# A change to a kernel

A Trainium2 kernel in Tile. Each change is traced through the code before it is run; then its result is given, and at the end why.

## The inputs

From the reference program:

~~~python
D_MODEL = 1024
BATCH = 1
SEQ = 256
DEPTH = 2
HEAD_DIM = 64
A_HEADS = 8
A_KV_HEADS = 2
A_GROUP = A_HEADS // A_KV_HEADS
A_WINDOW = 128
A_BLOCK = 128
A_BAND_BLOCKS = 3
B_HEADS = 8
GRID_W = 64
B_MAX_ROWS = 8
B_WIN_C = 16
B_QBLOCK_C = 16
B_KBAND_C = 32
FFN_HIDDEN = -(-8 * D_MODEL // (3 * 256)) * 256
ROPE_THETA = 10000.0
EPS = 1e-6
NEG = -1e30
A_Q_W = A_HEADS * HEAD_DIM
A_KV_W = A_KV_HEADS * HEAD_DIM
B_W = B_HEADS * HEAD_DIM
IN_WIDTHS = [A_Q_W, A_KV_W, A_KV_W, B_W, B_W, B_W, D_MODEL, D_MODEL]
IN_COLS = sum(IN_WIDTHS)
IN_SPLITS = np.cumsum(IN_WIDTHS)[:-1].tolist()
N_HEADS_A = 8
HEAD_DIM_A = 64
D_A = N_HEADS_A * HEAD_DIM_A
ATTN_PATTERNS = ((128, 1), (512, 4), (2048, 16))
ATTN_BLOCK = 128
NUM_BUCKETS = 32
MAX_DISTANCE = 2048
N_HEADS_M = 4
HEAD_DIM_M = 128
D_M = N_HEADS_M * HEAD_DIM_M
CONV_K = 4
MLSTM_CHUNK = 128
P_IN = 3 * D_A + 2 * D_M
D_FF = 2816
N_EXPERTS = 8
TOP_K = 2
D_FF_E = 3584
N_DENSE = (DEPTH + 1) // 2
N_MOE = DEPTH // 2
def setup_inputs(seed=0):
    out = dict(first_inputs(seed))
    for name, value in second_inputs(seed + 1).items():
        if name != "x":
            out[name + "_2"] = value
    return out
def setup_inputs(seed=0):
    import zlib
    import numpy as np
    out = dict(_drawn_inputs(seed))
    spreads = {}
    factors = {'attn_norm_g': 7.415,
     'q_norm_a': 8.0,
     'k_norm_a': 8.0,
     'sink_a': 8.0,
     'q_norm_b': 8.0,
     'k_norm_b': 8.0,
     'rel_bias_b': 2.836,
     'rel_bias_2': 3.507,
     'b_gate_2': 8.0,
     'conv_b_2': 8.0,
     'm_norm_g_2': 25.453,
     'router_b_2': 8.0}
    for name, (base, spread) in spreads.items():
        noise = np.random.default_rng([zlib.crc32(name.encode()), seed]).standard_normal(out[name].shape)
        drawn = base * np.exp(spread * noise) if base else spread * noise
        out[name] = __import__('jax').numpy.asarray(drawn.astype(out[name].dtype))
    for name, factor in factors.items():
        out[name] = (out[name] * factor).astype(out[name].dtype)
    return out
~~~

## The kernel

This version passes the check below. Parts that the changes do not touch are left out, as marked.

~~~python
import contextlib
import math
import numpy as np
import concourse.bass as bass
import concourse.tile as tile
from concourse import mybir
F32 = mybir.dt.float32
F32R = mybir.dt.float32r
I32 = mybir.dt.int32
AF = mybir.ActivationFunctionType
ALU = mybir.AluOpType
AX = mybir.AxisListType
S, D, NL, FF, FE, NE = 256, 1024, 2, 2816, 3584, 8
NEG = -1e30
ALPHA = (2.0 * NL) ** 0.25
TWO_PI = 2.0 * math.pi
MAGIC = 12582912.0
_BUFS = {
    "raw": 4, "wh": 5, "wl": 5, "s2": 24, "bc": 2, "tiny": 40, "mm": 4, "ax": 4,
    "gqb": 2, "hg": 2, "ropeg": 4, "taps": 2, "wif": 2, "bif": 2, "stats": 2, "rms": 4,
}
_AHEAD = 3
_WAIT = {"h": 3, "y": 2, "a": 0, "q": 4, "k": 3, "b": 2, "s0": 1, "s1": 1, "s2": 2, "s3": 2, "o": 1, "mix": 3, "u": 3, "x": 2, "n0": 2, "n1": 1}
_WAIT.update({f"m{i}": 1 for i in range(15)})
_WAIT.update({"q": 5, "s3": 3, "n0": 3, "m0": 0, "m2": 2})
_PAIRS = 3
_BESIDE = 1
_POOL = 2
_EVERY = 10
_EXTRA = ["0", "1", "2", "s2"]
_GROUPS = 1
_COLS = {}
def _constants():
    p = np.arange(128)
    cols = {}
    cols["ident"] = np.eye(128)
    cols["inv"] = np.tile((10000.0 ** (-np.arange(32, dtype=np.float64) / 32))[None, :], (128, 1))
    key = np.arange(S)[None, :]
    far = np.where(np.abs(key[:, :128] + 128 - p[:, None]) <= 128, 0.0, NEG)
    cols["mask"] = np.concatenate([far.T, np.zeros((128, 128)), far], axis=1)
    low = p[None, :] <= p[:, None]
    cols["cmask"] = np.where(low, 0.0, NEG)
    cols["cmaskT"] = np.where(low.T, 0.0, NEG)
    cols["upper"] = (p[:, None] <= p[None, :]).astype(float)
    cols["supper"] = (p[:, None] < p[None, :]).astype(float)
    cols["ones"] = np.ones((128, 128))
    cols["iota"] = np.tile(p[None, :] + 1.0, (128, 1))
    cols["rev8"] = np.tile((8.0 - np.arange(8))[None, :], (128, 1))
    at = 0
    for k, v in cols.items():
        cols[k] = v.astype(np.float32)
        _COLS[k] = (at, at + v.shape[1])
        at += v.shape[1]
    return np.ascontiguousarray(np.concatenate(list(cols.values()), axis=1))
_CST = _constants()
def _multiplicity():
    p = np.arange(128)[:, None]
    dist = np.concatenate([p - np.arange(128)[None, :], p + 128 - np.arange(256)[None, :]], axis=1)
    c = (
        ((dist >= 0) & (dist <= 128)).astype(int)
        + ((dist >= 0) & (dist <= 512) & (dist % 4 == 0))
        + ((dist >= 0) & (dist <= 2048) & (dist % 16 == 0))
    )
    return np.where(c > 0, np.log(np.maximum(c, 1)), NEG).astype(np.float32)
class _Nothing:
    shape = (128, 1)
    def __getattr__(self, name):
        return self
    def __call__(self, *a, **k):
        return self
    def __getitem__(self, i):
        return self
    def __enter__(self):
        return self
    def __exit__(self, *a):
        return None
    def __gt__(self, o):
        return self
class Weights:
    def __init__(self):
        self.pieces, self.parts = [], []
        self.size = {}
    def add(self, blocks, w, e):
        name = "wpre" if e is None else "wexp"
        per, sub = 2048 // w, 1024 // w
        for i in range(0, len(blocks), per):
            part = blocks[i : i + per]
            n = len(part)
            key = (name, e)
            at = self.size.get(key, 0)
            self.size[key] = at + 128 * n * w
            for j in range(0, n, sub):
                self.parts.append((len(self.pieces), j, min(sub, n - j)))
            self.pieces.append((name, e, at, n, w, part))
class Stream:
    def __init__(self, k, order, e=None):
        self.k, self.order, self.e = k, order, e
        self.used = self.split = self.loaded = self.over = 0
        self.raw, self.ready = {}, {}
        self.to_pool = 0
        self.done = -1
        self.slots, last, used = [], {}, {}
        ring, many = ["raw"] * _BUFS["raw"], {"raw": _BUFS["raw"], "s2": _GROUPS}
        wide = e is None
        for i, piece in enumerate(order.pieces):
            if wide and piece[0] == "wexp":
                ring, wide = _EXTRA + ring, False
            if i == len(order.pieces) - 12:
                ring = [a for a in ring if a != "bc"]
            a = ring.pop(0)
            ring.append(a)
            used[a] = used.get(a, -1) + 1
            slot = a, used[a] % many.get(a, 1)
            self.slots.append((a, last.get(slot, -1)))
            last[slot] = i
    def room(self, a, n, w):
        k = self.k
        if a == "raw":
            return [k.tl(k.ring, "raw", [128, n, w])], n
        if a == "bc":
            return [k.row(1024).rearrange("p (n w) -> p n w", w=w) for _ in range(2)], 1024 // w
        if a == "s2":
            return [k.s2(1, 512) for _ in range(n)], 1
        at = 2048 * int(a)
        return [k.wide[:, at : at + n * w].rearrange("p (n w) -> p n w", w=w)], n
    def load(self, upto):
        k = self.k
        while self.loaded < len(self.order.pieces) and (self.loaded < upto or self.slots[self.loaded][1] <= self.done):
            name, e, at, n, w, _ = self.order.pieces[self.loaded]
            size = 128 * n * w
            a = self.slots[self.loaded][0]
            if name == "wpre":
                src = k.io[name][at : at + size].rearrange("(p n c) -> p n c", p=128, n=n)
            else:
                e = self.e if e < 0 else e
                src = k.io[name][bass.ds(e, 1), at : at + size].rearrange("o (p n c) -> (o p) n c", p=128, n=n)
            tiles, per = self.room(a, n, w)
            for i, raw in enumerate(tiles):
                k.nc.sync.dma_start(raw, src[:, per * i : per * i + per])
            self.raw[self.loaded] = tiles, per
            self.loaded += 1
    def ahead(self, upto):
        k = self.k
        nc = k.nc
        parts = self.order.parts
        while self.split < min(upto, len(parts)):
            p, j, m = parts[self.split]
            e = self.order.pieces[p][1]
            self.load(p + 1)
            (tiles, per), w = self.raw[p], self.order.pieces[p][4]
            wh = k.tl(k.ring, "wh", [128, m, w], F32R)
            wl = k.tl(k.ring, "wl", [128, m, w], F32R)
            engine = nc.gpsimd if self.to_pool > 0 or e is not None and self.split % _EVERY == 0 else nc.vector
            self.to_pool -= 1
            step = min(m, per)
            for i in range(0, m, step):
                h, l = wh[:, i : i + step], wl[:, i : i + step]
                raw = tiles[(j + i) // per][:, (j + i) % per : (j + i) % per + step]
                nc.scalar.copy(h, raw)
                engine.tensor_tensor(l, raw, h.bitcast(F32), op=ALU.subtract)
            self.ready[self.split] = [(wh[:, i], wl[:, i]) for i in range(m)]
            self.split += 1
            if self.split == len(parts) or parts[self.split][0] != p:
                del self.raw[p]
                self.done = p
                self.load(0)
    def next(self):
        self.used += 1
        self.ahead(max(self.used, min(self.used + _AHEAD, self.over + _BUFS["wh"])))
        return self.ready.pop(self.used - 1)
    def release(self):
        self.over += 1
        self.ahead(min(self.used + _AHEAD, self.over + _BUFS["wh"]))
class Transposed:
    def __init__(self, k, make):
        self.k, self.make = k, make
        self.tiles = None
        self.gens, self.r, self.rh = {}, [None, None], [None, None]
    def parts(self):
        if self.tiles is None:
            k = self.k
            self.tiles = [k.tl(k.keep, tag, [128, 8, S], F32R) for tag in ("xTh", "xTl")]
        return self.tiles
    def feed(self, t, n):
        self.gens[t, n] = None
        self.gens[t, n] = self.k.go(self.make(t, n, self))
    def cut(self, t, n, src):
        hi, lo = (a[:, 4 * n : 4 * n + 4, 128 * t : 128 * t + 128] for a in self.parts())
        self.k.split_T(lambda i: src[:, 128 * i : 128 * i + 128], 4, hi, lo)
    def all(self):
        self.k.finish(*self.gens.values())
    def __call__(self, t, k):
        self.k.finish(self.gens[t, k // 4])
        hi, lo = self.parts()
        return hi[:, k, 128 * t : 128 * t + 128], lo[:, k, 128 * t : 128 * t + 128]
class Kernel:
    def __init__(self, tc, io, upto="all", orders=None):
        self.tc, self.nc, self.io = tc, tc.nc, io
        self.upto = upto
        self.dry = orders is None
        self.orders = [Weights(), Weights()] if orders is None else orders
        self.order = self.orders[0]
        self.stream = None if self.dry else Stream(self, self.order)
        self.uid = 0
        self.ev = 0
        self.side = []
    def tl(self, pool, tag, shape, dt=F32):
        self.uid += 1
        if self.dry:
            return _Nothing()
        return pool.tile(list(shape), dt, tag=tag, name=f"{tag}_{self.uid}", bufs=_BUFS.get(tag, 1))
    def s2(self, *shape, dt=F32):
        return self.tl(self.work, "s2", [128, *shape], dt)
    def row(self, *shape):
        return self.tl(self.work, "bc", [128, *shape])
    def tiny(self, *shape):
        return self.tl(self.small, "tiny", [128, *shape])
    def ax(self, *shape):
        return self.tl(self.psum, "ax", [128, *shape])
    def mm(self, *shape):
        return self.tl(self.psum, "mm", [128, *shape])
    def c(self, name):
        a, b = _COLS[name]
        return self.cst[:, a:b]
    def bcast_row(self, dst, src, queue=None):
        (queue or self.nc.gpsimd).dma_start(dst, src.partition_broadcast(128))
    def go(self, gen):
        self.side.append(gen)
        self.step(gen)
        return gen
    def step(self, gen):
        try:
            next(gen)
        except StopIteration:
            self.side.remove(gen)
    def tick(self):
        for g in list(self.side):
            if g in self.side:
                self.step(g)
    def wait(self, name):
        for _ in range(_WAIT[name]):
            yield
    def until(self, *gens):
        while any(g in self.side for g in gens):
            yield
    def finish(self, *gens):
        for g in gens:
            while g in self.side:
                self.tick()
    def begin(self, blocks, w=512, e=None):
        if self.dry:
            self.order.add(blocks, w, e)
    def parts(self, n, w=512):
        sub = 1024 // w
        for j in range(0, n, sub):
            m = min(sub, n - j)
            yield j, ([(_Nothing(), _Nothing())] * m if self.dry else self.stream.next())
    def used(self):
        if not self.dry:
            self.stream.release()
    def mac(self, out, x, w, first, last):
        nc = self.nc
        (xh, xl), (wh, wl) = x, w
        nc.tensor.matmul(out, xh, wh, start=first, stop=False)
        nc.tensor.matmul(out, xh, wl, start=False, stop=False)
        nc.tensor.matmul(out, xl, wh, start=False, stop=last)
    def project(self, lhs, nk, cols, done, k0=0, w=512, outer=0):
        self.begin([(128 * (k0 + k), cols) for k in range(nk)], w)
        sub = 1024 // w
        out = [None, None]
        def part(t, j, blocks):
            if out[t] is None:
                out[t] = self.mm(w)
            for i, b in enumerate(blocks):
                k = j + i
                self.mac(out[t], lhs(t, k), b, k == 0, k == nk - 1)
            if j + len(blocks) == nk:
                done(t, out[t])
            self.tick()
        it = list(range(0, nk, sub))
        inner = len(it) - outer
        gen = self.parts(nk, w)
        for _ in range(inner):
            j, blocks = next(gen)
            for t in range(2):
                part(t, j, blocks)
            self.used()
        rest = list(gen)
        for t in range(2):
            for j, blocks in rest:
                part(t, j, blocks)
                if t:
                    self.used()
    def project_T(self, xT, arr, l, c0, done):
        nc = self.nc
        self.begin([(128 * k, [(arr, (l,), c0, 512)]) for k in range(8)])
# ... lines 297 to 299 left out
        for j, blocks in self.parts(8):
# ... lines 301 to 313 left out
            self.used()
    def evac(self, dst, src):
        nc = self.nc
        self.ev += 1
        if self.ev % 2:
            nc.scalar.copy(dst, src)
        else:
            nc.vector.tensor_copy(dst, src)
    def rstd(self, ss, shape, scale, eps):
        nc = self.nc
        r = self.tiny(*shape)
        nc.gpsimd.tensor_scalar(r, ss, scale, eps, op0=ALU.mult, op1=ALU.add)
        mh = self.mhalf
        nc.gpsimd.tensor_tensor(r, r, mh.to_broadcast([128, *shape]), op=ALU.pow)
        return r
    def split_T(self, src, n, hi, lo, scale=None):
        nc = self.nc
        ps = self.ax(n, 128)
        for i in range(n):
            nc.tensor.transpose(ps[:, i], src(i), self.c("ident"))
        if scale is None:
            nc.scalar.copy(hi, ps)
            nc.vector.tensor_tensor(lo, ps, hi.bitcast(F32), op=ALU.subtract)
        else:
            nc.scalar.activation(hi, ps, AF.Copy, scale=scale)
            nc.vector.scalar_tensor_tensor(lo, ps, scale, hi.bitcast(F32), op0=ALU.mult, op1=ALU.subtract)
    def to_T(self, src, n, dst):
        nc = self.nc
        ps = self.ax(n, 128)
        for i in range(n):
            nc.tensor.transpose(ps[:, i], src(i), self.c("ident"))
        self.evac(dst, ps)
    def plain(self, t, n, xT):
        z = slice(512 * n, 512 * n + 512)
        yield
        xT.cut(t, n, self.x[t][:, z])
# ... lines 350 to 369 left out
    def normed(self, g, b, also=None):
        st = [self.tiny(2, 6) for _ in range(2)]
        def f(t, n, xT):
            nc = self.nc
            V = nc.vector
            x = self.x[t]
            V.bn_stats(st[t][:, n], x[:, 512 * n : 512 * n + 512])
            if n == 0:
                yield from self.until_set(xT.gens, (t, 1))
                yield from self.until(xT.gens[t, 1])
                return
            mv = self.tiny(2)
            V.bn_aggr(mv, st[t])
            r = self.rstd(mv[:, 1:2], (1,), 1.0, 1e-5)
            if t == 0 and not self.dry:
                self.stream.to_pool = _POOL
            Z = [slice(512 * i, 512 * i + 512) for i in range(2)]
            for z in Z:
                V.scalar_tensor_tensor(x[:, z], x[:, z], mv[:, 0:1], g[:, z], op0=ALU.subtract, op1=ALU.mult)
            for z in Z:
                V.scalar_tensor_tensor(x[:, z], x[:, z], r, b[:, z], op0=ALU.mult, op1=ALU.add)
            for i in range(2):
                yield from self.wait("n1" if i else "n0")
                xT.cut(t, i, x[:, Z[i]])
            if also is not None:
                also(t)
        return f
    def until_set(self, d, key):
        while key not in d:
            yield
    def rope_tables(self):
        nc = self.nc
        pos = self.tiny(2)
        V = nc.gpsimd
        V.tensor_copy(pos, self.pos)
        ang, n, nh, nl, t0 = [self.s2(2, 32) for _ in range(5)]
        def less(a, v):
            V.tensor_scalar(t0, a, v, None, op0=ALU.mult)
            V.tensor_tensor(ang, ang, t0, op=ALU.subtract)
# ... lines 409 to 415 left out
        rest, parts = TWO_PI, []
# ... lines 417 to 442 left out
    def rope_gains(self, g, scale):
        V = self.nc.vector
        gc = self.tl(self.small, "ropeg", [128, 2, 64])
        gs = self.tl(self.small, "ropeg", [128, 2, 64])
        for half in range(2):
            a = slice(32 * half, 32 * half + 32)
            b = slice(32 - 32 * half, 64 - 32 * half)
            ga = g[:, None, a].to_broadcast([128, 2, 32])
            gb = g[:, None, b].to_broadcast([128, 2, 32])
            V.scalar_tensor_tensor(gc[:, :, a], self.cos, scale, ga, op0=ALU.mult, op1=ALU.mult)
            V.scalar_tensor_tensor(gs[:, :, a], self.sin if half else self.nsin, scale, gb, op0=ALU.mult, op1=ALU.mult)
        return gc, gs
# ... lines 455 to 468 left out
    def rope(self, qn, nh, gains, t, out):
        V = self.nc.vector
        gc, gs = gains
        sw = self.s2(nh, 64)
        V.tensor_tensor(
            sw.rearrange("p h (two d) -> p h two d", two=2),
            qn.rearrange("p h (two d) -> p h two d", two=2)[:, :, ::-1, :],
            gs[:, t].rearrange("p (two d) -> p two d", two=2)[:, None].to_broadcast([128, nh, 2, 32]),
            op=ALU.mult,
        )
        V.tensor_tensor(qn, qn, gc[:, t, None].to_broadcast([128, nh, 64]), op=ALU.mult)
        V.tensor_tensor(out, qn, sw, op=ALU.add)
    def softmax_pair(self, t, h0, q, k, v, bias, nk, sink, o):
        nc = self.nc
        V = nc.vector
        nt = nk // 128
        ps = self.ax(2, nk)
        P = self.s2(2, nk)
        for i in range(2):
            for kt in range(nt):
                nc.tensor.matmul(ps[:, i, 128 * kt : 128 * kt + 128], q(t, h0 + 2 * i), k(h0 + 2 * i, kt), start=True, stop=True)
        yield from self.wait("s0")
        mx, nm, den = self.tiny(2), self.tiny(2), self.tiny(2)
        for i in range(2):
# ... lines 493 to 498 left out
        V.tensor_scalar(nm, mx, -1.0, None, op0=ALU.mult)
        yield from self.wait("s1")
        for i in range(2):
            nc.scalar.activation(P[:, i], P[:, i], AF.Exp, bias=nm[:, i : i + 1], accum_out=den[:, i : i + 1])
# ... lines 503 to 510 left out
        PT = P.rearrange("p a (b c) -> p (a b) c", c=128)
        for i in range(2 * nt):
            nc.tensor.transpose(pt[:, i], PT[:, i], self.c("ident"))
        self.evac(PT, pt)
        yield from self.wait("s3")
        po = ps[:, 0, 0:128].rearrange("p (a b) -> p a b", a=2)
        for i in range(2):
# ... lines 518 to 524 left out
        live = []
# ... lines 526 to 546 left out
    def heads_out(self, o, y, t):
        y[t] = None
        yield from self.wait("o")
        hi, lo = self.s2(4, 128, dt=F32R), self.s2(4, 128, dt=F32R)
        f = o.rearrange("p h d -> p (h d)")
        self.split_T(lambda i: f[:, 128 * i : 128 * i + 128], 4, hi, lo)
        y[t] = hi, lo
    def ffn(self, xT, gate_up, down, first, nxt):
        nc = self.nc
        (ga, gi, g0), (ua, ui, u0) = gate_up
        da, di = down
        x = self.x
        done = 0
        nj = FF // 256
        for seg in (6, 5):
            uT = {}
            def hidden(j, t, ps):
                u = self.s2(2, 256)
                if xT.r[t] is None:
                    nc.scalar.activation(u[:, 0], ps[:, 0:256], AF.Silu)
                    nc.vector.tensor_tensor(u[:, 1], ps[:, 256:512], u[:, 0], op=ALU.mult)
                else:
                    nc.scalar.activation(u[:, 0], ps[:, 0:256], AF.Silu, scale=xT.r[t])
                    nc.vector.scalar_tensor_tensor(u[:, 1], ps[:, 256:512], xT.r[t], u[:, 0], op0=ALU.mult, op1=ALU.mult)
                yield from self.wait("u")
                d = self.s2(4, 128, dt=F32R)
                self.split_T(lambda i: u[:, 1, 128 * i : 128 * i + 128], 2, d[:, 0:2], d[:, 2:4])
                uT[j, t] = d
            gens = {}
            def start(j):
                return lambda t, ps: gens.__setitem__((j, t), self.go(hidden(j, t, ps)))
            for j in range(done, done + seg):
                cols = [(ga, gi, g0 + 256 * j, 256), (ua, ui, u0 + 256 * j, 256)]
                self.project(xT, 8, cols, start(j), outer=4 if j == 0 else 0)
            def lhs(t, k):
                j = done + k // 2
                self.finish(gens[j, t])
                d = uT[j, t]
                return d[:, k % 2], d[:, 2 + k % 2]
            last = done + seg == nj
            for n in range(2):
                def add(t, ps):
                    xs = x[t][:, 512 * n : 512 * n + 512]
                    if done == 0 and first != 1.0:
                        nc.vector.scalar_tensor_tensor(xs, xs, first, ps, op0=ALU.mult, op1=ALU.add)
                    else:
                        nc.vector.tensor_tensor(xs, xs, ps, op=ALU.add)
                    if last:
                        nxt.feed(t, n)
                self.project(lhs, 2 * seg, [(da, di, 512 * n, 512)], add, k0=2 * done, outer=4 if last and n else 0)
            done += seg
    def branches(self, G, which, l):
        V = self.nc.vector
        for br, (wait, y, arr, side) in enumerate(which):
            def lhs(t, k):
                self.finish(wait)
                return y[t][0][:, k], y[t][1][:, k]
            for n in range(2):
                def gated(t, ps):
                    z = D * side + 512 * n
                    g = G[t][:, z : z + 512]
                    V.scalar_tensor_tensor(g, g, 1.0, ps, op0=ALU.add, op1=ALU.mult)
                    if br:
                        V.tensor_tensor(G[t][:, 512 * n : 512 * n + 512], G[t][:, 512 * n : 512 * n + 512], G[t][:, D + 512 * n : D + 512 * n + 512], op=ALU.add)
                        self.mixed[t, n] = self.go(self.mix(G, t, n))
                self.project(lhs, 4, [(arr, (l,), 512 * n, 512)], gated, outer=2 if br else 0)
    def mix(self, G, t, n):
        yield from self.wait("mix")
        hi, lo = self.s2(4, 128, dt=F32R), self.s2(4, 128, dt=F32R)
        self.split_T(lambda i: G[t][:, 512 * n + 128 * i : 512 * n + 128 * i + 128], 4, hi, lo, scale=0.5)
        self.mixed_T[t, n] = hi, lo
    def mixed_lhs(self, t, k):
        self.finish(self.mixed[t, k // 4])
        hi, lo = self.mixed_T[t, k // 4]
        return hi[:, k % 4], lo[:, k % 4]
    def heads_g(self, l):
        hg = self.tl(self.small, "hg", [128, 264])
        self.bcast_row(hg, self.io["heads_g"][l])
        return hg
    def first_block(self, l, xT, nxt, heads):
        nc = self.nc
        V = nc.vector
# ... lines 629 to 637 left out
        G = [self.tl(self.keep, f"gate{t}", [128, 2 * D]) for t in range(2)]
        W = lambda c0, n: [("w_in", (l,), c0, n)]
# ... lines 640 to 657 left out
        def prep_k(t, ps):
            V.tensor_scalar(va[:, t], ps[:, 128:256], xT.r[t], None, op0=ALU.mult)
            kn = yield from self.head_norm(ps[:, 0:128], 2, xT.r[t])
            yield
            kd = self.s2(2, 2, 64)
            self.rope(kn, 2, gains["k"], t, kd[:, :, 0])
            V.tensor_copy(kd[:, :, 1], kd[:, :, 0])
            yield from self.wait("k")
            f = kd.rearrange("p h two d -> p h (two d)")
            self.to_T(lambda i: f[:, i], 2, kT[:, :, 128 * t : 128 * t + 128])
        later = lambda f: lambda t, ps: prep.append(self.go(f(t, ps)))
        def keep_v(t, ps):
            vb[t] = self.s2(512)
            V.tensor_scalar(vb[t], ps, xT.r[t], None, op0=ALU.mult)
        vb = {}
        self.project(xT, 8, W(1792, 512), keep_v, outer=4)
        self.project(xT, 8, W(0, 512), later(prep_q))
        self.project(xT, 8, W(512, 256), later(prep_k), w=256)
        ya, yb = {}, {}
        pa = list(prep)
        A = self.go(self.attention(
# ... lines 679 to 685 left out
        def prep_b(dst, gain):
            def f(t, ps):
                qn = yield from self.head_norm(ps, 8, xT.r[t])
                V.tensor_tensor(qn, qn, gain[:, None].to_broadcast([128, 8, 64]), op=ALU.mult)
                yield from self.wait("b")
                d = self.s2(4, 128)
                r = qn.rearrange("p h d -> p (h d)")
                self.to_T(lambda i: r[:, 128 * i : 128 * i + 128], 4, d)
                dst[t] = d
            return f
        self.project(xT, 8, W(768, 512), later(prep_b(qT2, gqb)))
        self.project(xT, 8, W(1280, 512), later(prep_b(kT2, gkb)))
        B = self.go(self.attention(
# ... lines 699 to 705 left out
            def tanh(t, ps):
                nc.scalar.activation(G[t][:, 512 * j : 512 * j + 512], ps, AF.Tanh, scale=xT.rh[t])
# ... lines 708 to 712 left out
        xT = Transposed(self, self.scaled(g))
        for n in range(2):
            def add(t, ps):
                xs = x[t][:, 512 * n : 512 * n + 512]
                V.tensor_tensor(xs, xs, ps, op=ALU.add)
                xT.feed(t, n)
            self.project(self.mixed_lhs, 8, [("w_out", (l,), 512 * n, 512)], add, outer=4 if n else 0)
        self.ffn(xT, (("w_gate", (l,), 0), ("w_up", (l,), 0)), ("w_down", (l,)), 1.0, nxt)
    def log_sigmoid(self, f, shape):
        nc = self.nc
        V = nc.vector
# ... lines 724 to 743 left out
    def conv(self, ps, taps, h, xx, wait):
        nc = self.nc
        V = nc.vector
# ... lines 747 to 756 left out
    def mlstm(self, l, deps, xx, thz, mg, bif, wif, out):
        nc = self.nc
        V, T = nc.vector, nc.tensor
# ... lines 760 to 805 left out
        ps = self.ax(4, 128)
# ... lines 807 to 809 left out
        nc.scalar.activation(kt, ps, AF.Copy, scale=0.5 * sc)
        lf = yield from self.log_sigmoid(gf, (2, 4))
        ps = self.ax(3, 4)
# ... lines 813 to 820 left out
        C = None
        for t in range(2):
            z = slice(128 * t, 128 * t + 128)
            mx = self.tiny(4)
            A, W = self.s2(4, 128), self.s2(4, 128)
# ... lines 826 to 862 left out
            if t == 0:
                V.tensor_tensor(kt, kt, A[:, :, 127:128].to_broadcast([128, 4, 128]), op=ALU.mult)
                yield from self.wait("m11")
                C = vv[:, 3]
# ... lines 867 to 900 left out
            out[t] = hi, lo
    def ln_rows(self, l, i):
        g, b = self.row(D), self.row(D)
        self.bcast_row(g, self.io["ln_g"][l, i])
        self.bcast_row(b, self.io["ln_b"][l, i])
        return g, b
    def second_block(self, l, xT):
        nc, io = self.nc, self.io
        V = nc.vector
# ... lines 910 to 925 left out
        G = [self.tl(self.keep, f"gate{t}", [128, 2 * D]) for t in range(2)]
        xx, thz, convs = {}, {}, []
        def conv(c, ps):
            for i in range(2):
                convs.append(self.go(self.conv(ps[:, i], taps[:, c + i], c + i, xx, None)))
        def tanh_z(t, ps):
            thz[t] = self.s2(512)
            nc.scalar.activation(thz[t], ps, AF.Tanh, scale=0.5)
# ... lines 934 to 936 left out
        M = self.go(self.mlstm(l, convs, xx, thz, mg, bif, wif, ym))
        qT, kT, va = {}, {}, {}
        def keep(dst, scale):
            def f(c, ps):
                d = self.s2(2, S)
                nc.scalar.activation(d, ps, AF.Copy, scale=scale)
                dst[c // 2] = d
            return f
        def keep_v(t, ps):
            va[t] = self.s2(512)
            self.evac(va[t], ps)
        self.project_T(xT, "w_in_2", l, 0, keep(qT, 0.125))
        self.project_T(xT, "w_in_2", l, 512, keep(kT, 1.0))
        self.project(xT, 8, [("w_in_2", (l,), 1024, 512)], keep_v)
        half = lambda h: slice(64 * (h % 2), 64 * (h % 2) + 64)
        pair = lambda h: (h // 4, h // 2 % 2)
        A = self.go(self.attention(
# ... lines 954 to 963 left out
                def gate(t, ps):
                    g = G[t][:, D * n + 512 * j : D * n + 512 * j + 512]
                    V.tensor_tensor(g, ps, bg[:, 512 * j : 512 * j + 512], op=ALU.add)
                    nc.scalar.activation(g, g, AF.Tanh, scale=0.5)
                self.project(xT, 8, [("w_gate_2", (l,), D * n + 512 * j, 512)], gate)
        if l % 2:
            self.load_router()
        self.mixed, self.mixed_T = {}, {}
        self.branches(G, ((M, ym, "w_br_m_2", 1), (A, ya, "w_br_a_2", 0)), l)
        g, b = self.ln_rows(l, 0)
        xT = Transposed(self, self.normed(g, b, None if l % 2 == 0 else self.split_x))
        for n in range(2):
            def add(t, ps):
                xs = x[t][:, 512 * n : 512 * n + 512]
                V.scalar_tensor_tensor(xs, xs, ALPHA, ps, op0=ALU.mult, op1=ALU.add)
                xT.feed(t, n)
            self.project(self.mixed_lhs, 8, [("w_o_2", (l,), 512 * n, 512)], add, outer=4 if n else 0)
        g, b = self.ln_rows(l, 1)
        if l % 2 == 0:
            nxt = Transposed(self, self.normed(g, b))
            self.ffn(xT, (("ffn_w13_2", (l // 2,), 0), ("ffn_w13_2", (l // 2,), FF)), ("ffn_w2_2", (l // 2,)), ALPHA, nxt)
            return nxt
        if self.upto == "pre":
            xT.all()
            for t in range(2):
                nc.sync.dma_start(io["out"][128 * t : 128 * t + 128], x[t])
            return
        self.moe(xT)
        self.last_norm(g, b)
    def last_norm(self, g, b):
        nc = self.nc
        V = nc.vector
        st, mv, r, m = [], [], [], []
        for t in range(2):
            st.append(self.tiny(2, 6))
            mv.append(self.tiny(2))
            for n in range(2):
                V.bn_stats(st[t][:, n], self.x[t][:, 512 * n : 512 * n + 512])
            V.bn_aggr(mv[t], st[t])
            r.append(self.rstd(mv[t][:, 1:2], (1,), 1.0, 1e-5))
        for t in range(2):
            for n in range(2):
                z = slice(512 * n, 512 * n + 512)
                x = self.x[t][:, z]
                V.scalar_tensor_tensor(x, x, mv[t][:, 0:1], g[:, z], op0=ALU.subtract, op1=ALU.mult)
                V.scalar_tensor_tensor(x, x, r[t], b[:, z], op0=ALU.mult, op1=ALU.add)
            nc.sync.dma_start(self.io["out"][128 * t : 128 * t + 128], self.x[t])
    def load_router(self):
        nc, io = self.nc, self.io
        V = nc.vector
        rw = self.s2(8, 8)
        nc.gpsimd.dma_start(rw, io["router_w"])
        rs = self.tl(self.small, "r_w", [128, 8, 16], F32R)
        nc.scalar.copy(rs[:, :, 0:8], rw)
        V.tensor_tensor(rs[:, :, 8:16], rw, rs[:, :, 0:8].bitcast(F32), op=ALU.subtract)
        rb = self.tl(self.small, "r_b", [128, 8])
        self.bcast_row(rb, io["router_b"])
        self.router = rs, rb
    def split_x(self, t):
        nc = self.nc
        if t == 0:
            self.xh = self.tl(self.keep, "gate0", [128, 2, D], F32R)
            self.xl = self.tl(self.keep, "gate1", [128, 2, D], F32R)
        nc.scalar.copy(self.xh[:, t], self.x[t])
        nc.vector.tensor_tensor(self.xl[:, t], self.x[t], self.xh[:, t].bitcast(F32), op=ALU.subtract)
    def route(self, xT):
        nc, io = self.nc, self.io
        V, T = nc.vector, nc.tensor
        x = self.x
        rs, rb = self.router
        L = self.tiny(2, 8)
        for t in range(2):
            ps = self.ax(16)
            for k in range(8):
                xh, xl = xT(t, k)
                T.matmul(ps, xh, rs[:, k], start=k == 0, stop=False)
                T.matmul(ps, xl, rs[:, k], start=False, stop=k == 7)
            V.tensor_tensor(L[:, t], ps[:, 0:8], rb, op=ALU.add)
            V.tensor_tensor(L[:, t], L[:, t], ps[:, 8:16], op=ALU.add)
        bc = [128, 2, 8]
        rev = self.c("rev8")[:, None].to_broadcast(bc)
        def top(L):
            v, at, oh = self.tiny(2), self.tiny(2), self.tiny(2, 8)
            V.reduce_max(v, L, axis=AX.X)
            V.tensor_tensor(oh, L, v[:, :, None].to_broadcast(bc), op=ALU.is_equal)
            V.tensor_tensor(oh, oh, rev, op=ALU.mult)
            V.reduce_max(at, oh, axis=AX.X)
            V.tensor_tensor(oh, oh, at[:, :, None].to_broadcast(bc), op=ALU.is_equal)
            return v, oh
        v1, o1 = top(L)
        V.scalar_tensor_tensor(L, o1, -3e38, L, op0=ALU.mult, op1=ALU.add)
        v2, o2 = top(L)
        e, w = self.tiny(2), self.tiny(2)
        V.tensor_tensor(e, v2, v1, op=ALU.subtract)
        nc.scalar.activation(e, e, AF.Exp)
        V.tensor_scalar(w, e, 1.0, None, op0=ALU.add)
        V.reciprocal(w, w)
        V.tensor_tensor(e, e, w, op=ALU.mult)
        keep = lambda n: self.tl(self.small, n, [128, 2, 8])
        gate, sel, key = keep("r_gate"), keep("r_sel"), keep("r_key")
        V.tensor_tensor(sel, o1, o2, op=ALU.add)
        V.tensor_tensor(o1, o1, w[:, :, None].to_broadcast(bc), op=ALU.mult)
        V.tensor_tensor(o2, o2, e[:, :, None].to_broadcast(bc), op=ALU.mult)
        V.tensor_tensor(gate, o1, o2, op=ALU.add)
        ps = self.ax(3, 8)
        T.matmul(ps[:, 0], self.c("supper"), sel[:, 0], start=True, stop=True)
        T.matmul(ps[:, 1], self.c("ones"), sel[:, 0], start=True, stop=False)
        T.matmul(ps[:, 1], self.c("supper"), sel[:, 1], start=False, stop=True)
        V.scalar_tensor_tensor(key, ps[:, 0:2], 1.0, sel, op0=ALU.add, op1=ALU.mult)
        self.gate, self.key = gate, key
        ps = self.ax(8)
        T.matmul(ps, self.c("ones"), sel[:, 0], start=True, stop=False)
        T.matmul(ps, self.c("ones"), sel[:, 1], start=False, stop=True)
        most = self.tiny(1)
        V.reduce_max(most, ps, axis=AX.X)
        self.most = self.tl(self.small, "r_most", [128, 1], I32)
        V.tensor_copy(self.most, most)
        for t in range(2):
            V.tensor_scalar(x[t], x[t], ALPHA, None, op0=ALU.mult)
    def gather(self, key, side, got):
        nc = self.nc
        V, T = nc.vector, nc.tensor
        oh = self.s2(4, 128, dt=F32R)
        for t in range(2):
            V.tensor_scalar(oh[:, t], self.c("iota"), key[:, t], None, op0=ALU.is_equal)
        yield
        ps = self.ax(2, 128)
        for t in range(2):
            T.transpose(ps[:, t], oh[:, t].bitcast(F32), self.c("ident"))
        nc.scalar.copy(oh[:, 2:4], ps)
        both = self.tl(self.keep, ("xTh", "xTl")[side], [128, 2, 8, 128], F32R)
        for c0 in range(0, 8, 4):
            for i, src in enumerate((self.xh, self.xl)):
                yield
                ps = self.ax(4, 128)
                for c in range(4):
                    for t in range(2):
                        z = slice(128 * (c0 + c), 128 * (c0 + c) + 128)
                        T.matmul(ps[:, c], src[:, t, z], oh[:, t], start=t == 0, stop=t == 1)
                self.evac(both[:, i, c0 : c0 + 4], ps)
        parts = [both[:, 0], both[:, 1]]
        got += [oh, *parts]
    def expert(self, e, got, gate, between):
        nc = self.nc
        V, T = nc.vector, nc.tensor
        gen, parts = got
        self.finish(gen)
        oh, xh, xl = (_Nothing(),) * 3 if self.dry else parts
        hT, gens = {}, {}
        def hidden(j, ps):
            u = self.s2(2, 256)
            nc.scalar.activation(u[:, 0], ps[:, 0:256], AF.Silu)
            V.tensor_tensor(u[:, 1], ps[:, 256:512], u[:, 0], op=ALU.mult)
            yield from self.wait("h")
            d = self.s2(4, 128, dt=F32R)
            self.split_T(lambda i: u[:, 1, 128 * i : 128 * i + 128], 2, d[:, 0:2], d[:, 2:4])
            hT[j] = d
        def scatter(n, ps):
            yh, yl = self.s2(512, dt=F32R), self.s2(512, dt=F32R)
            nc.scalar.copy(yh, ps)
            V.tensor_tensor(yl, ps, yh.bitcast(F32), op=ALU.subtract)
            yield from self.wait("y")
            for t in range(2):
                ps = self.ax(512)
                T.matmul(ps, oh[:, 2 + t], yh, start=True, stop=False)
                T.matmul(ps, oh[:, 2 + t], yl, start=False, stop=True)
                xs = self.x[t][:, 512 * n : 512 * n + 512]
                V.scalar_tensor_tensor(xs, ps, gate[:, t], xs, op0=ALU.mult, op1=ALU.add)
                yield
        nj = FE // 256
        nxt = None
        for j in range(nj):
            if j == nj - 3:
                nxt = between()
            self.begin([(128 * k, [("exp_w13_2", (0,), 256 * j, 256), ("exp_w13_2", (0,), FE + 256 * j, 256)]) for k in range(8)], e=e)
            ps = self.mm(512)
            for k0, blocks in self.parts(8):
                for i, b in enumerate(blocks):
                    k = k0 + i
                    self.mac(ps, (xh[:, k], xl[:, k]), b, k == 0, k == 7)
                if k == 7:
                    gens[j] = self.go(hidden(j, ps))
                self.tick()
                self.used()
        nk = FE // 128
        for n in range(2):
            self.begin([(128 * k, [("exp_w2_2", (0,), 512 * n, 512)]) for k in range(nk)], e=e)
            ps = self.mm(512)
            for k0, blocks in self.parts(nk):
                for i, b in enumerate(blocks):
                    k = k0 + i
                    self.finish(gens[k // 2])
                    d = hT[k // 2]
                    self.mac(ps, (d[:, k % 2], d[:, 2 + k % 2]), b, k == 0, k == nk - 1)
                if k == nk - 1:
                    last = self.go(scatter(n, ps))
                self.tick()
                self.used()
        return nxt, last
    def moe(self, xT):
        nc, tc = self.nc, self.tc
        V = nc.vector
        self.route(xT)
        col = lambda a, e: a[:, :, e : e + 1]
        def gather(e):
            got = []
            return self.go(self.gather(col(self.key, e), e % 2, got)), got
        got = gather(0)
        for e in range(NE):
            got, last = self.expert(e, got, col(self.gate, e), lambda: gather(e + 1) if e + 1 < NE else None)
        self.finish(last)
        n = nc.values_load(self.most[0:1, 0:1], min_val=0, max_val=S)
        with tc.If(n > 128):
            V.tensor_scalar(self.key, self.key, -128.0, None, op0=ALU.add)
            with tc.For_i(0, NE) as e, self.again(e):
                got = []
                gen = self.go(self.gather(col(self.key, 0), 0, got))
                _, last = self.expert(-1, (gen, got), col(self.gate, 0), lambda: None)
                self.finish(last)
                for a in (self.key, self.gate):
                    spare = self.tiny(2, 8)
                    V.tensor_copy(spare, a)
                    V.tensor_copy(a[:, :, 0:7], spare[:, :, 1:8])
    @contextlib.contextmanager
    def again(self, e):
        before = self.order, self.stream
        self.order = self.orders[1]
        self.stream = None if self.dry else Stream(self, self.order, e)
        yield
        self.order, self.stream = before
    def run(self):
        nc, tc, io = self.nc, self.tc, self.io
        with tc.tile_pool(name="keep", bufs=1) as self.keep, tc.tile_pool(name="ring", bufs=1) as self.ring, \
             tc.tile_pool(name="work", bufs=1) as self.work, tc.tile_pool(name="small", bufs=1) as self.small, \
             tc.tile_pool(name="psum", bufs=4, space=bass.MemoryType.PSUM) as self.psum, tc.manual_schedule():
            self.pos = self.tl(self.small, "posi", [128, 2], I32)
            nc.gpsimd.dma_start(self.pos, io["pos"])
            heads = self.heads_g(0)
            self.x = [self.tl(self.keep, f"x{t}", [128, D]) for t in range(2)]
# ... lines 1203 to 1208 left out
            nc.sync.dma_start(self.x[1], io["x"][128:256])
            if not self.dry:
                self.stream.load(2)
            nc.sync.dma_start(self.cst[:, 160:], io["cst"][:, 160:])
            if not self.dry:
                self.stream.load(_BUFS["raw"])
            self.mhalf = self.tl(self.small, "mhalf", [128, 1])
            nc.gpsimd.memset(self.mhalf, -0.5)
            xT = Transposed(self, self.scaled(g))
            for n in range(2):
                for t in range(2):
                    xT.feed(t, n)
            xT.all()
            self.tables = self.go(self.rope_tables())
            for l in range(NL):
# ... lines 1224 to 1233 left out
                if self.upto == f"a{l}":
                    xT.all()
                    for t in range(2):
                        nc.sync.dma_start(io["out"][128 * t : 128 * t + 128], self.x[t])
# ... lines 1238 to 1241 left out
def _bias_b(rb):
# ... lines 1243 to 1251 left out
    at = np.where(valid, dr * rb.shape[3] + np.clip(dc, 0, 30), n)
    flat = np.concatenate([rb.reshape(2, 8, n), np.full((2, 8, 1), NEG, np.float32)], axis=2)
    got = flat[:, :, at]
    return np.ascontiguousarray(got.transpose(0, 2, 1, 3, 4)).reshape(2, 128, 8 * 6 * 64)
def _bias_d(rb):
    p = np.arange(128)[:, None]
    dist = np.concatenate([p - np.arange(128)[None, :], p + 128 - np.arange(256)[None, :]], axis=1)
    d = np.maximum(dist, 0)
    far = np.log(np.maximum(d, 16).astype(np.float32) / np.float32(16)) / np.float32(math.log(128)) * np.float32(16)
    bucket = np.where(d < 16, d, np.minimum(16 + far.astype(np.int32), 31))
    return rb[bucket].transpose(0, 2, 1)
# ... lines 1263 to 1284 left out
_PRE = ("w_in", "w_proj_a", "w_proj_b", "w_out", "w_gate", "w_up", "w_down",
        "w_in_2", "w_gate_2", "w_br_a_2", "w_br_m_2", "w_o_2", "ffn_w13_2", "ffn_w2_2")
def _pack(out, order, inp, name, e):
    for n, at_e, at, nb, w, part in order.pieces:
        if (n, at_e) != (name, e):
            continue
        rows = []
        for k0, cols in part:
            rows.append(np.concatenate([inp[r[0]][r[1]][k0 : k0 + 128, r[2] : r[2] + r[3]] for r in cols], axis=1))
        block = np.concatenate(rows, axis=1)
        out[at : at + block.size] = block.reshape(-1)
def build(inp, upto="all"):
    import concourse.bacc as bacc
    nc = bacc.Bacc("TRN2", target_bir_lowering=False, num_devices=1)
    arrays = _small(inp)
    io = {k: nc.dram_tensor(f"in_{k}", v.shape, mybir.dt.from_np(v.dtype), kind="ExternalInput").ap() for k, v in arrays.items()}
    sizes = {"wpre": (sum(int(np.prod(inp[k].shape)) for k in _PRE),), "wexp": (NE, 3 * D * FE)}
    for k, shape in sizes.items():
        io[k] = nc.dram_tensor(f"in_{k}", shape, F32, kind="ExternalInput").ap()
    io["out"] = nc.dram_tensor("out_0_dram", (S, D), F32, kind="ExternalOutput").ap()
    dry = Kernel(_Nothing(), {k: _Nothing() for k in io}, upto)
    dry.run()
    with tile.TileContext(nc) as tc:
        Kernel(tc, io, upto, dry.orders).run()
    arrays["wpre"] = np.zeros(sizes["wpre"], np.float32)
    arrays["wexp"] = np.zeros(sizes["wexp"], np.float32)
    _pack(arrays["wpre"], dry.orders[0], inp, "wpre", None)
    for e in range(NE):
        _pack(arrays["wexp"][e], dry.orders[0], {n: inp[n][:, e] for n in ("exp_w13_2", "exp_w2_2")}, "wexp", 0)
    return nc, {f"in_{k}": v for k, v in arrays.items()}
def kernel(**inputs):
    from concourse.bass_utils import run_bass_kernel_spmd
    nc, arrays = build({k: np.asarray(v) for k, v in inputs.items()})
    r = run_bass_kernel_spmd(nc, [arrays], core_ids=[0])
    return r.results[0]["out_0_dram"].reshape(1, S, D)
~~~

## The check

Each version is built for the chip and then run in the instruction-level simulator with its race detector on. The run must end, and the outputs must be finite and agree with the reference within bounds. A version can fail by a data race, a semaphore race, a deadlock, NaN or inf, wrong values, a read of memory that it has not written, or a refusal by the build. The simulator fills memory that was never written with NaN and refuses most reads of bytes that still belong to an earlier tile. Tile gives a tile its slot at its first write; tiles of one tag take their slots in the order in which the code first writes them, while other ready work may be reordered; a deadlock over slots is found when the kernel is built.

## Change 1, to the kernel above

~~~diff
--- before.py
+++ after.py
@@ -27,8 +27,8 @@
 _BESIDE = 1
 _POOL = 2
 _EVERY = 10
-_EXTRA = ["0", "1", "2", "s2"]
-_GROUPS = 1
+_EXTRA = ["0", "1", "2", "s2", "s2"]
+_GROUPS = 2
 _COLS = {}
 def _constants():
     p = np.arange(128)
~~~

### Trace

1. The diff has one hunk, two constants.
   - `_EXTRA` gains a second `"s2"`: one more staging entry for expert weights in `Stream.__init__`, drawn from tag `s2` of pool `work`.
   - `_GROUPS` goes 1 to 2: the modulus `many["s2"]` used for `slot`.
   - No PSUM bank or pool size changes; `_BUFS["s2"]` stays 24.

2. Ring bookkeeping. At the first `wexp` piece, `ring = _EXTRA + ring` has 5 + 4 = 9 entries instead of 8. Counting expert pieces from 0, `"s2"` falls on 3, 4, 12, 13, 21, 22, 30, 31, 39, 40. `used[a] % 2` gives slot 0 to 3, 12, 30, 39 or their equivalents by alternation, and slot 1 to 4, 13, 31, 40. So `last` is nine pieces back: 39 depends on 30, and 40 on 31. The `"0"`, `"1"`, `"2"` entries likewise become nine apart, each guarded by its own `last`. Does a staging area get reloaded before its split? `self.slots[self.loaded][1] <= self.done` closes that, since the split reads are already emitted by then.

3. Room per piece. Expert width is 512, so `per = 2048 // w` = 4 blocks, and `room` returns `[k.s2(1, 512) for _ in range(n)]`, four tiles. Two live pieces occupy 8 of the 24 `s2` slots, against 4 before. Shapes stay legal: `per` is 1, `step = min(m, per)` is 1, and the index `tiles[(j + i) // per]` covers 0 to 3.

4. First loads. They start while the branch projections of the last layer are being emitted. Printed holders there include `ya`: 4 tiles, with 8 staged making 12. The tiles inside `attention` and `mlstm` are partly left out, so no total is claimed for that point.

5. How many slots does an expert hold? Pieces per expert: 14 values of j times 2 gives 28, then 2 times 7 gives 14, total 42. Each `hidden` makes `d = self.s2(4, 128, dt=F32R)`, kept in `hT[j]`. Both n passes read every `hT[k // 2]`, so all 14 stay live until the n = 1 pass. `gather` makes one `oh`, needed by `scatter` through `oh[:, 2 + t]` for n = 0 and 1. At `j == nj - 3`, j = 11, `between()` starts the next gather, whose `oh` also lives until the next expert's scatter. That is 14 + 1 + 1 = 16.

6. Last `hidden` of expert 0, j = 13: its `u` is still live when `d` is written. `go` and three ticks put this at 58 used parts; the split has reached 61 parts, half of piece 30. Staged: 2 tiles of piece 30 and 4 of piece 31. Live: 13 + 1 + 2 + 6 = 22, and `d` makes 23. It fits.

7. End of the n = 0 pass of expert 0. Pieces 0 to 34 are consumed, so used = 70 parts. `ahead(min(73, 69 + 5))` has split 73 parts: pieces up to 35 and half of 36, so `done` = 35. `load(0)` then reaches piece 44, whose `last` is 35. Pieces 39 and 40 were therefore loaded and are unsplit: 8 tiles. Live: 14 + 2 + 8 = 24, every slot.

8. `scatter(0, ps)` now runs `yh, yl = self.s2(512, dt=F32R), self.s2(512, dt=F32R)` and `nc.scalar.copy(yh, ps)`, wanting a 25th and a 26th slot. Can anything be freed first?
   - The 14 `d` tiles need the n = 1 matmuls, emitted later on weights not all split yet.
   - Pieces 39 and 40 need `nc.scalar.copy(h, raw)`, emitted later on ScalarE; under `tc.manual_schedule()` each engine issues its instructions in the order in which the kernel wrote them, so those copies stand behind the blocked `yh` copy.
   - The current `oh` needs this scatter, and the next `oh` the next expert.
   
   Every holder waits on something behind `yh`. With one group the count was 20, then 22 with `yh` and `yl`, which fits.

9. Other places. The spill loop calls the same `expert` with `between` returning None, and holds one `oh` fewer; it comes after the fault. Operands of the subtraction on GpSimd stay in SBUF, so the rule that this engine cannot touch PSUM is kept.

10. Weighing: the slot cycle of step 8 is fixed by code order, independent of timing and values, and arises in expert 0. No data hazard was found beside it. The forecast is a deadlock over `s2` slots, reported at build.

Verdict before the run: it deadlocks (chance of passing: 4 in 100).

### Result

The version deadlocked.

~~~text
DeadlockException: Deadlock detected!
Tile s2_2488_12442 (needed by I-12444, InstTensorTensor from kernel.py::1124) is waiting for a slot of tag 's2' of pool 'work' (bufs=24); all of that tag's slots are held by s2_2228_11365, s2_2271_11556, s2_2285_11610, s2_2298_11663, s2_2310_11717, s2_2330_11789, s2_2344_11843, s2_2358_11897, s2_2370_11949, s2_2386_12014, s2_2397_12053, s2_2406_12084, s2_2424_12178, s2_2437_12231, s2_2449_12285, s2_2453_12297, s2_2454_12298, s2_2455_12299, s2_2456_12300, s2_2461_12329, s2_2462_12330, s2_2463_12331, s2_2464_12332, s2_2487_12441.
Tile wh_2498_12486 (needed by I-12488, InstTensorCopy from kernel.py::159) is waiting for a slot of tag 'wh' of pool 'ring' (bufs=5); all of that tag's slots are held by wh_2482_12419, wh_2485_12431, wh_2490_12446, wh_2493_12461, wh_2496_12475.
If the tiles on a line above must be live at the same time, raise bufs= for their tag or give some of them another tag.
  line 1317, in kernel: nc, arrays = build({k: np.asarray(v) for k, v in inputs.items()})
  line 1307, in build: with tile.TileContext(nc) as tc:
~~~

## Trying a fix

Step 8 found it. The blocked tile `s2_2488_12442`, line 1124, is `yl`; `s2_2487_12441` is `yh`, and 2453 to 2456 and 2461 to 2464 are the eight staged tiles among 24. A repair must emit both writes after enough `d` tiles are finished with.

~~~diff
--- before.py
+++ after.py
@@ -1120,4 +1120,6 @@
             hT[j] = d
         def scatter(n, ps):
+            for _ in range(4):
+                yield
             yh, yl = self.s2(512, dt=F32R), self.s2(512, dt=F32R)
             nc.scalar.copy(yh, ps)
~~~

Four yields put `yh` and `yl` after the first three parts of the n = 1 pass, which are the last readers of three `d` tiles. Then 11 + 2 + 8 + 2 = 23 of 24 slots. `ps` stays longer in one of four `mm` banks. The main risk is j = 13 in later experts: 13 `d`, two `oh`, eight staged and one `u` make exactly 24, and `d` can follow only once `u` is released by its transposes. Chance of passing: 84 in 100.

The patched version passed the check.

The run confirms that the delayed writes end the slot cycle with both staging groups kept; the patched version was not run on a chip. It cures the fault rather than quieting the check. The patch demands more than was needed in saying that a repair must emit both writes later: `yh` had its slot, and for `yl` it was enough that the matmuls that read it come after the last reader of one more `d`. In return `scatter` starts later and holds its `mm` bank longer, also for n = 1, where no `d` tile is still waiting for a reader. The spill loop calls the same `expert`, so no other place needs mending.

## Why change 1 failed

The deciding rule, from the message, is that a write waits while all of its tag's slots are held, so a slot must be freed by work that does not itself stand behind that write; the work may be emitted later on another engine. Here the first n = 1 part frees one `d` slot, enough for `yh` and not for `yl`, whose reader in `scatter` stands before the later n = 1 matmuls. The single staging group protected the first kernel: 14 + 2 + 4 + 2 = 22.

On a chip. The build stops while the instructions are being ordered, so no program exists and nothing reaches a chip.

The trace in hindsight. Steps 5, 7 and 8 decided it: right cause, tag and place.

Step 8 is false in two phrases. "Every holder waits on something behind `yh`": the first n = 1 part was already split, so the first `d` was freed and `yh` took its slot. Only `yl` waits, at the subtraction. "stand behind the blocked `yh` copy": `yh` was not blocked; wh_2490, wh_2493 and wh_2496, made after it, are held, and the next split stops for want of a `wh` slot.

Step 6 says that `u` "is still live when `d` is written". The transposes are the last readers of `u` and come before the first write to `d`, so `u` can give up its slot first.

The counts 24 and 22 recount correctly. Step 4's open doubt about the branch phase is settled: the deadlock names expert-phase tiles, and the patched version passed with both groups staged there.

To carry over. When a change stages more tiles in a shared tag, count that tag's live tiles where its long-lived holders peak, here between the two passes over `hT`. Then check which holders can still be freed by work that does not stand behind the waiting write, before naming the tile that blocks.
